# A change to a kernel

A Trainium2 kernel in raw Bass. Each change is traced through the code before it is run; then its result is given, and at the end why.

## The inputs

From the reference program:

~~~python
D_MODEL = 2048
BATCH = 1
SEQ = 256
DEPTH = 1
CHUNK = 64
ROPE_THETA = 10000.0
NORM_EPS = 1e-6
NEG_INF = -1e30
SWA_WINDOW = 128
SWA_WIN_CHUNKS = SWA_WINDOW // CHUNK
SWA_HEADS = 16
SWA_KV_HEADS = 4
SWA_HEAD_DIM = 64
SWA_WIDTH = SWA_HEADS * SWA_HEAD_DIM
MLA_HEADS = 8
MLA_Q_RANK = 512
MLA_KV_RANK = 512
MLA_NOPE_DIM = 128
MLA_ROPE_DIM = 64
MLA_V_DIM = 128
MLA_QK_DIM = MLA_NOPE_DIM + MLA_ROPE_DIM
MLA_WIDTH = MLA_HEADS * MLA_V_DIM
Q_BLOCK = 128
MIX_WIDTH = SWA_WIDTH + MLA_WIDTH
IN_SIZES = (SWA_WIDTH, SWA_KV_HEADS * SWA_HEAD_DIM, SWA_KV_HEADS * SWA_HEAD_DIM,
            MLA_Q_RANK, MLA_KV_RANK, MLA_ROPE_DIM)
IN_COLS = 1024 + 256 + 256 + 512 + 512 + 64
D_FF = 5632
MAX_OFFSET_CHUNKS = 1024
kernel_name = "hybrid_swa_sink_mla_macaron_layer"
_drawn_inputs = setup_inputs
def setup_inputs(seed: int = 0) -> dict:
    key = jax.random.key(seed)
    ks = jax.random.split(key, 32)
    f32 = jnp.float32
    def w(k, shape, fan_in):
        return jax.random.normal(k, shape, f32) * (fan_in ** -0.5)
    def gain(k, n):
        return 1.0 + 0.05 * jax.random.normal(k, (DEPTH, n), f32)
    x = jax.random.normal(ks[0], (BATCH, SEQ, D_MODEL), f32)
    offsets = jax.random.randint(ks[1], (BATCH, 1), 0, MAX_OFFSET_CHUNKS, dtype=jnp.int32) * CHUNK
    positions = (offsets + jnp.arange(SEQ, dtype=jnp.int32)[None, :]).astype(jnp.int32)
    return {
        "x": x,
        "positions": positions,
        "g_pre_ffn1": gain(ks[2], D_MODEL),
        "w_gate1": w(ks[3], (DEPTH, D_MODEL, D_FF), D_MODEL),
        "w_up1": w(ks[4], (DEPTH, D_MODEL, D_FF), D_MODEL),
        "w_down1": w(ks[5], (DEPTH, D_FF, D_MODEL), D_FF),
        "g_post_ffn1": gain(ks[6], D_MODEL),
        "g_pre_mix": gain(ks[7], D_MODEL),
        "w_in": w(ks[8], (DEPTH, D_MODEL, IN_COLS), D_MODEL),
        "attn_sinks": 0.5 * jax.random.normal(ks[9], (DEPTH, SWA_HEADS), f32),
        "g_q_a": gain(ks[10], MLA_Q_RANK),
        "w_q_b": w(ks[11], (DEPTH, MLA_Q_RANK, MLA_HEADS * MLA_QK_DIM), MLA_Q_RANK),
        "g_kv_a": gain(ks[12], MLA_KV_RANK),
        "w_kv_b": w(ks[13], (DEPTH, MLA_KV_RANK, MLA_HEADS * (MLA_NOPE_DIM + MLA_V_DIM)), MLA_KV_RANK),
        "g_out_a": gain(ks[14], SWA_WIDTH),
        "g_out_b": gain(ks[15], MLA_WIDTH),
        "w_out": w(ks[16], (DEPTH, MIX_WIDTH, D_MODEL), MIX_WIDTH),
        "g_post_mix": gain(ks[17], D_MODEL),
        "g_pre_ffn2": gain(ks[18], D_MODEL),
        "w_gate2": w(ks[19], (DEPTH, D_MODEL, D_FF), D_MODEL),
        "w_up2": w(ks[20], (DEPTH, D_MODEL, D_FF), D_MODEL),
        "w_down2": w(ks[21], (DEPTH, D_FF, D_MODEL), D_FF),
        "g_post_ffn2": gain(ks[22], D_MODEL),
        "g_final": gain(ks[23], D_MODEL),
    }
def setup_inputs(seed=0):
    import zlib
    import numpy as np
    out = dict(_drawn_inputs(seed))
    spreads = {}
    factors = {'attn_sinks': 8.0, 'g_post_ffn2': 3.582}
    for name, (base, spread) in spreads.items():
        noise = np.random.default_rng([zlib.crc32(name.encode()), seed]).standard_normal(out[name].shape)
        drawn = base * np.exp(spread * noise) if base else spread * noise
        out[name] = __import__('jax').numpy.asarray(drawn.astype(out[name].dtype))
    for name, factor in factors.items():
        out[name] = (out[name] * factor).astype(out[name].dtype)
    return out
~~~

## The kernel

This version passes the check below. Parts that the changes do not touch are left out, as marked.

~~~python
from contextlib import ExitStack
import numpy as np
import concourse.bass as bass
from concourse import mybir
F32 = mybir.dt.float32
F32R = mybir.dt.float32r
BF16 = mybir.dt.bfloat16
I32 = mybir.dt.int32
ALU = mybir.AluOpType
ACT = mybir.ActivationFunctionType
AX = mybir.AxisListType
P = 128
D = 2048
TOK = 256
NT = TOK // P
FF = 5632
CHUNK = 64
EPS = 1e-6
NEG = -1e30
COLS = 512
KT = 2
SLOTS = 4
KD = D // P
KF = FF // P
UP_UNITS = KD // KT
GU_UNITS = 2 * UP_UNITS
FCH = FF // COLS
DN_UNITS = KF // KT
DCH = D // COLS
QH, KVH, HD = 16, 4, 64
GRP = QH // KVH
MH, NOPE, ROPE_D, VD = 8, 128, 64, 128
QKD = NOPE + ROPE_D
RANK = 512
HALF = HD // 2
SWA_SCALE = HD ** -0.5
MLA_SCALE = QKD ** -0.5
COL_Q, COL_KV, COL_CQ, COL_CKV, COL_KR = 0, 1024, 1536, 2048, 2560
GAINS = [("g_pre_ffn1", 16), ("g_pre_mix", 16), ("g_pre_ffn2", 16), ("g_q_a", 4), ("g_kv_a", 4),
         ("g_out_a", 8), ("g_out_b", 8)]
GAIN_AT = {}
# ... lines 42 to 45 left out
GAIN_ROWS = _n
GAIN_1 = GAINS[0][1]
TWO_PI = 6.2831850
INV_TWO_PI_80 = 192406520023089232379658
INV_TWO_PI = [float(INV_TWO_PI_80 >> at & (1 << 12) - 1) * 2.0 ** (at - 80) for at in (66, 54, 42, 30, 18)]
MIX = {}
def _mix_chunks():
    m = 0
    names = ["q0", "q1", "kv", "kr", "cq", "ckv", "qb0", "qb1", "qb2", "kvb0", "kvb1", "kvb2", "kvb3",
             "oa0", "oa1", "oa2", "oa3", "ob0", "ob1", "ob2", "ob3"]
    for i, name in enumerate(names):
        units = 1 if name == "kr" else (RANK // P // KT if name[:2] in ("qb", "kv") and name[-1].isdigit()
                                        else 4 if name[:2] in ("oa", "ob") else UP_UNITS)
        MIX[name] = dict(first=m, units=units, last=m + units - 1, pair=2 * ((i + 1) % 2), number=i)
        m += units
    return m
MIX_UNITS = _mix_chunks()
GROUPS = [
    ("qa0", 18, 20), ("qa1", 18, 20), ("qa2", 25, 27), ("qa3", 25, 27), ("ka0", 32, 34), ("ka1", 32, 34),
    ("kr", 35, 36), ("s0", 37, 38), ("cq0", 38, 39), ("s1", 39, 40), ("o0", 39, 40), ("cq1", 40, 41),
    ("s2", 41, 42), ("o1", 41, 42), ("s3", 43, 44), ("o2", 43, 44), ("s4", 45, 46), ("o3", 45, 46),
    ("ckv0", 45, 46), ("ckv1", 46, 47), ("s5", 47, 48), ("o4", 47, 48), ("oa0", 48, 49), ("s6", 49, 50),
    ("o5", 49, 50), ("oa1", 50, 51), ("s7", 51, 52), ("o6", 51, 52), ("qn0", 52, 53), ("o7", 53, 54),
    ("oa2", 53, 54), ("qn1", 54, 55), ("oa3", 55, 56), ("qn2", 55, 56), ("qn3", 56, 57), ("kn0", 56, 57),
    ("qr0", 57, 58), ("kn1", 57, 58), ("qr1", 58, 59), ("kn2", 59, 60), ("kn3", 60, 61), ("s8", 62, 63),
    ("s9", 64, 65), ("o8", 64, 65), ("s10", 65, 66), ("s11", 66, 67), ("o9", 66, 67), ("s12", 67, 68),
    ("o10", 67, 68), ("s13", 68, 69), ("o11", 68, 69), ("o12", 69, 70), ("ob0", 69, 70), ("o13", 70, 71),
    ("ob1", 70, 71), ("ob2", 71, 72), ("ob3", 72, 73)]
CUT_GROUPS = [n for n, _, _ in GROUPS if n[:2] in ("cq", "ck", "oa", "ob")]
STEPS = [("swa", s // NT, s % NT) for s in range(KVH * NT)]
STEPS += [("mla", 0, 0), ("mla", 4, 0), ("mla", 0, 1), ("mla", 2, 1), ("mla", 4, 1), ("mla", 6, 1)]
N_SWA = KVH * NT
SCORES_AT = [35, 37, 39, 41, 43, 45, 47, 49, 60, 62, 63, 64, 65, 66]
SOFTMAX_AFTER = [m + 1 for m in SCORES_AT]
def step_shape(s):
    kind, _, t = STEPS[s]
    return (2, 2 * P) if kind == "mla" and t == 1 else (4, P)
PRE = D // P // 2
HID = COLS // P // 2
G_PRE1, G_HID1 = 0, PRE
G_PREM = G_HID1 + HID * FCH
G_MIX = G_PREM + PRE
G_PRE2 = G_MIX + len(GROUPS)
G_HID2 = G_PRE2 + PRE
GROUP = {n: G_MIX + i for i, (n, _, _) in enumerate(GROUPS)}
C_PRE1, C_HID1 = 0, PRE
C_PREM = C_HID1 + HID * FCH
C_MIX = C_PREM + PRE
C_PRE2 = C_MIX + len(CUT_GROUPS)
C_HID2 = C_PRE2 + PRE
CUT = {n: C_MIX + i for i, n in enumerate(CUT_GROUPS)}
ACT_MOVES = {"q0": 12, "q1": 19, "kv": 27, "kr": 28, "qb0": 46, "qb1": 48, "qb2": 50, "kvb0": 52,
             "kvb1": 54, "kvb2": 56, "kvb3": 58, "oa0": 62, "oa1": 66, "oa2": 70, "oa3": 74}
ACT_MOVED = {n: i + 1 for i, n in enumerate(ACT_MOVES)}
DVE_MOVES = {"cq": 36, "ckv": 43, "ob0": 78, "ob1": 82, "ob2": 86}
DVE_MOVED = {"cq": 1, "ckv": 2, "ob0": 3, "ob1": 4, "ob2": 5, "ob3": 6}
RMS = {n: i + 1 for i, n in enumerate(["h1", "y1", "hm", "cq", "ckv", "a", "b", "ym", "h2", "y2", "hf"])}
H_GROUPS_AT = {"h1": {0: (0, 1), 1: (2,), 2: (3,), 3: (4,), 4: (5,), 5: (6,), 6: (7,)},
               "hm": {0: (0, 1), 1: (2, 3), 3: (4, 5), 5: (6, 7)}}
H_MOVED_AFTER = {"h1": {j: (j,) for j in range(8)}, "hm": {2: (0, 1), 3: (2, 3), 4: (4, 5), 5: (6,), 6: (7,)}}
H_SQUARED_AFTER = {7: 0, 8: 1}
RMS_PARTS = {9: (0, 1), 10: (2,), 11: (3,)}
H_GROUPS_AT["h2"], H_MOVED_AFTER["h2"] = H_GROUPS_AT["hm"], H_MOVED_AFTER["hm"]
PRE_GAIN = {"h1": "g_pre_ffn1", "hm": "g_pre_mix", "h2": "g_pre_ffn2"}
ROPED = {"q0": 1, "q1": 2, "ka": 3, "kr": 4, "qb": 5}
# ... lines 111 to 114 left out
    plan, unit, uses, last, slot = {}, 0, [0] * SLOTS, [None] * SLOTS, 0
    for name, layer, length, times in bodies:
        slots = [(slot + j) % SLOTS for j in range(length)]
# ... lines 118 to 130 left out
def build(nc, x, positions, gains, g_post_ffn1, g_post_mix, g_post_ffn2, g_final, w_gate1, w_up1,
          w_down1, w_gate2, w_up2, w_down2, w_in, w_q_b, w_kv_b, w_out, attn_sinks, inv_freq, out):
    ctx = ExitStack()
    with ctx:
        def sb(name, shape, dt=F32):
            return ctx.enter_context(nc.sbuf_tensor(name, shape, dt))
        def overlay(region, *groups):
            made, widest = {}, 0
            for group in groups:
                with ExitStack() as scope:
                    for name, shape, dt in group:
                        made[name] = scope.enter_context(nc.sbuf_tensor(name, shape, dt))
                widest = max(widest, sum(int(np.prod(s[1:])) * (2 if d == BF16 else 4) for _, s, d in group))
            sb(region, [P, widest // 4])
            return made
        def sem(name):
            return ctx.enter_context(nc.semaphore(name))
        h = sb("h", [P, NT, D])
        w_raw = sb("w_raw", [P, SLOTS, KT * COLS])
        w_hi = sb("w_hi", [P, SLOTS, KT * COLS], F32R)
        w_lo = sb("w_lo", [P, SLOTS, KT * COLS], F32R)
        y = sb("y", [P, NT, D])
        glu = sb("glu", [P, 2, COLS])
        ident = sb("ident", [P, P])
        gain = sb("gain", [P, GAIN_ROWS])
        stat = sb("stat", [P, 108])
# ... lines 157 to 165 left out
        xT_hi, xT_lo, post_gain, v_mla, final_gain = (
            two[k] for k in ("xT_hi", "xT_lo", "post_gain", "v_mla", "final_gain"))
# ... lines 168 to 179 left out
        kaT, v_shift, kr, kr_dup, krT, q_rope, qnT, qrT = (
            one[k] for k in ("kaT", "v_shift", "kr", "kr_dup", "krT", "q_rope", "qnT", "qrT"))
# ... lines 182 to 195 left out
        bank = ctx.enter_context(nc.psum_tensor("bank", [P, 8, 512], F32))
        SSQ_Y, SSQ_H, RS_Y, RS_H = 0, 8, 10, 12
        SSQ_C, RS_C = 14, 18
        SSQ_A, RS_A, SSQ_B, RS_B = 22, 24, 26, 28
        MX, NM, DS, SUM_Y = 32, 36, 40, 44
        SUM, ESK, RD = 60, 76, 92
        raw_loaded = [sem(f"raw_loaded{s}") for s in range(SLOTS)]
        hi_ready, lo_ready, units_used = sem("hi_ready"), sem("lo_ready"), sem("units_used")
# ... lines 204 to 210 left out
        group_done, group_hi, group_moved = sem("group_done"), sem("group_hi"), sem("group_moved")
# ... lines 212 to 216 left out
        act_moved, dve_moved, latent_squared = sem("act_moved"), sem("dve_moved"), sem("latent_squared")
# ... lines 218 to 222 left out
        mix0 = plan["mix", 1]["n0"]
# ... lines 224 to 230 left out
        def group_bank(g):
            return 4 + g % 2
        def columns(w, k0, col):
            return w[k0 * P:(k0 + KT) * P, bass.ds(col, COLS)].rearrange("(k p) n -> p k n", p=P)
        def mix_source(name, u):
            if name == "kr":
                return w_in[:, COL_KR:COL_KR + ROPE_D].rearrange("(k p) n -> p k n", p=P)
            j = int(name[-1]) if name[-1].isdigit() else 0
            at = {"q0": COL_Q, "q1": COL_Q + COLS, "kv": COL_KV, "cq": COL_CQ, "ckv": COL_CKV}
            if name in at:
                return columns(w_in, KT * u, at[name])
            if name[:2] == "qb":
                return columns(w_q_b, KT * u, COLS * j)
            if name[:3] == "kvb":
                return columns(w_kv_b, KT * u, COLS * j)
            return columns(w_out, KT * u + (8 if name[:2] == "ob" else 0), COLS * j)
# ... lines 247 to 249 left out
            def load(b, j, source, c=0):
                s, back = b["slots"][j], b["back"][j]
                if back is not None:
                    sp.wait_ge(lo_ready, b["length"] * c + b["n0"] + j - back + 1)
                dst = w_raw[:, s, :].rearrange("p (k n) -> p k n", n=source.shape[2])
                sp.dma_start(dst, source).then_inc(raw_loaded[s], 16)
            def load_x(q):
                cols = slice(COLS * q, COLS * (q + 1))
                sp.dma_start(h[:, :, cols], x[:, cols].rearrange("(t p) n -> p t n", p=P)).then_inc(x_loaded[q], 16)
            def load_gain(i):
                g, n = gains[i]
                at = GAIN_AT[GAINS[i][0]]
                dst = gain_rows_1 if i == 0 else gain_rows_2[at - GAIN_1:at - GAIN_1 + n, :]
                sp.dma_start(dst, g.rearrange("(k p) -> k p", p=P)).then_inc(gains_loaded[min(i, 1)], 16)
# ... lines 264 to 267 left out
                def load_gate_up(b, col, c=0):
                    for j in range(GU_UNITS):
                        load(b, j, columns(w_gate if j < UP_UNITS else w_up, KT * (j % UP_UNITS), col), c)
                        if b["n0"] == 0 and j < 3:
                            load_x(j + 1)
                        if b["n0"] == 0 and 3 <= j < 3 + len(gains) - 1:
                            load_gain(j - 2)
# ... lines 275 to 314 left out
        def _(act):
            def cut_hi(b, j, c=0):
                s, back = b["slots"][j], b["back"][j]
                act.wait_ge(raw_loaded[s], 16 * b["per"][s] * c + 16 * (b["uses"][s] + j // SLOTS + 1))
                if back is not None:
                    act.wait_ge(units_used, b["length"] * c + b["n0"] + j - back + 1)
                nc.scalar.activation(w_hi[:, s, :], w_raw[:, s, :], ACT.Copy).then_inc(hi_ready, 1)
            def group_to_hi(g, dst, g0):
                act.wait_ge(group_done, g + 1)
                for k in range(2):
                    last = nc.scalar.activation(dst[:, k, :], bank[:, group_bank(g), TOK * k:TOK * (k + 1)],
                                                ACT.Copy, scale=gain[:, g0 + k:g0 + k + 1])
                last.then_inc(group_hi, 1)
            def h_to_xT_hi(what, g):
                group_to_hi(pre_group[what] + g, xT_hi[:, 2 * g:2 * g + 2, :], GAIN_AT[PRE_GAIN[what]] + 2 * g)
            def square_h(what, t):
                if what == "h1":
                    for q in range(4):
                        act.wait_ge(x_loaded[q], 16)
                else:
                    act.wait_ge(h_ready, h_count[what] + 4)
                last = nc.scalar.activation(y[:, t, :], h[:, t, :], ACT.Square,
                                            accum_out=stat[:, SSQ_H + t:SSQ_H + t + 1])
                if t == NT - 1:
                    last.then_inc(h_squared, 1)
            def silu(layer, c):
                act.wait_ge(units_used, GU_UNITS * c + up0[layer] + UP_UNITS)
                for t in range(NT):
                    last = nc.scalar.activation(glu[:, t, :], bank[:, t, :], ACT.Silu,
                                                scale=stat[:, RS_H + t:RS_H + t + 1])
                last.then_inc(silu_done, 1)
            def hidden_hi(layer, c):
                for g in range(HID):
                    act.wait_ge(group_done, HID * c + hid_group[layer] + g + 1)
                    src = bank[:, group_bank(hid_group[layer] + g), :].rearrange("p (k t) -> p k t", k=2)
                    nc.scalar.activation(hT_hi[:, bass.ds(4 * c + 2 * g, 2), :], src, ACT.Copy).then_inc(group_hi, 1)
            def square_y(layer, c):
                for t in range(NT):
                    if t == 0:
                        act.wait_ge(y_whole, c + DCH * (layer - 1) + 1)
                    else:
                        act.wait_ge(units_used, DN_UNITS * c + down0[layer] + DN_UNITS)
                    nc.scalar.activation(glu[:, t, :], bank[:, t, :], ACT.Square,
                                         accum_out=stat[:, bass.ds(SSQ_Y + 4 * t + c, 1)]).then_inc(y_squared, 1)
            def square_mix(i):
                act.wait_ge(dve_moved, DVE_MOVED[f"ob{i}"])
                for t in range(NT):
                    last = nc.scalar.activation(pT[:, t, :], glu[:, t, :], ACT.Square,
                                                accum_out=stat[:, SSQ_Y + 4 * t + i:SSQ_Y + 4 * t + i + 1])
                last.then_inc(y_squared, NT)
            def ffn(layer, before_it):
                b = plan["up_first", layer]
                for j in range(GU_UNITS):
# ... lines 368 to 374 left out
                    if j == 12:
                        if layer == 1:
                            act.wait_ge(gain_ready, 2)
                        act.wait_ge(rms_ready, RMS[f"h{layer}"])
                        silu(layer, 0)
                b = plan["up", layer]
# ... lines 381 to 388 left out
                for j in range(DN_UNITS):
# ... lines 390 to 392 left out
                    if j == 10 and layer == 1:
                        act.wait_ge(turns_ready, 1)
                        nc.scalar.activation(sin[:], turn[:, 6], ACT.Sin, scale=TWO_PI)
                        nc.scalar.activation(cos[:], turn[:, 7], ACT.Sin, scale=TWO_PI).then_inc(table_ready, 1)
# ... lines 397 to 402 left out
            def before_ffn1():
                act.wait_ge(gain_ready, 1)
            def before_ffn2():
                square_mix(3)
            def move(name, pieces, rs, need):
                act.wait_ge(units_used, mix0 + MIX[name]["last"] + 1)
                act.wait_ge(rms_ready, RMS[need])
                for t in range(NT):
                    for dst, col, n in pieces(t):
                        last = nc.scalar.activation(dst, bank[:, MIX[name]["pair"] + t, col:col + n], ACT.Copy,
                                                    scale=stat[:, rs + t:rs + t + 1])
                last.then_inc(act_moved, 1)
            def exps(s):
                kind, _, _ = STEPS[s]
                heads, keys = step_shape(s)
                act.wait_ge(max_ready, s + 1)
                if s >= 2:
                    act.wait_ge(group_done, GROUP[f"s{s - 2}"] + 1)
                for i in range(heads):
                    at = keys * (i // 2)
# ... lines 423 to 431 left out
            for j in range(MIX_UNITS):
                cut_hi(b, j)
                if j == 2:
                    square_y(1, DCH - 1)
                for g in H_MOVED_AFTER["hm"].get(j, ()):
                    h_to_xT_hi("hm", g)
                if j in H_SQUARED_AFTER:
                    square_h("hm", H_SQUARED_AFTER[j])
                for name, after in ACT_MOVES.items():
                    if after != j:
                        continue
                    i = int(name[-1]) if name[-1].isdigit() else 0
                    if name in ("q0", "q1"):
                        move(name, lambda t: [(q_raw[:, t, COLS * i:COLS * (i + 1)], 0, COLS)], RS_H, "hm")
                    elif name == "kv":
                        move(name, lambda t: [(kav[:, t, :], 0, COLS)], RS_H, "hm")
                    elif name == "kr":
                        move(name, lambda t: [(kr[:, t, :], 0, ROPE_D)], RS_H, "hm")
                    elif name[:2] == "qb":
                        move(name, lambda t: [(qb[:, t, COLS * i:COLS * (i + 1)], 0, COLS)], RS_C, "cq")
                    elif name[:3] == "kvb":
                        if i == 0:
                            act.wait_ge(scores_done, N_SWA)
                        move(name, lambda t: [(kn[:, t, 2 * i + e, :], 2 * P * e, P) for e in range(2)]
                             + [(v_mla[:, t, 2 * i + e, :], 2 * P * e + P, P) for e in range(2)], RS_C + 2, "ckv")
                    else:
                        if i == 0:
                            act.wait_ge(group_done, GROUP["qr1"] + 1)
                        move(name, lambda t: [(y[:, t, COLS * i:COLS * (i + 1)], 0, COLS)], RS_A, "a")
                if j in (37, 44):
                    i = int(j == 44)
                    act.wait_ge(dve_moved, i + 1)
                    for t in range(NT):
                        col = SSQ_C + 2 * i + t
# ... lines 466 to 482 left out
                if j in (54, 55):
                    t = j - 54
                    act.wait_ge(group_moved, GROUP[f"o{N_SWA - NT + t}"] + 1)
                    last = nc.scalar.activation(square_a[:, t, :], out_a[:, t, :], ACT.Square,
                                                accum_out=stat[:, SSQ_A + t:SSQ_A + t + 1])
                    if t == NT - 1:
                        last.then_inc(o_squared, 1)
                if j in (72, 73):
                    t = j - 72
                    act.wait_ge(group_moved, GROUP[f"o{len(STEPS) - 1}"] + 1)
                    act.wait_ge(scores_done, len(STEPS))
                    last = nc.scalar.activation(square_b[:, t, :], out_b[:, t, :], ACT.Square,
                                                accum_out=stat[:, SSQ_B + t:SSQ_B + t + 1])
# ... lines 496 to 502 left out
            for q in range(4):
                act.wait_ge(h_ready, h_count["hf"] + q + 1)
                for t in range(NT):
                    cols = slice(COLS * q, COLS * (q + 1))
                    last = nc.scalar.activation(y[:, t, cols], h[:, t, cols], ACT.Square,
                                                accum_out=stat[:, SSQ_Y + 4 * t + q:SSQ_Y + 4 * t + q + 1])
            last.then_inc(h_squared, 1)
            act.wait_ge(h_gained, 4)
            act.wait_ge(rms_ready, RMS["hf"])
            for q in range(4):
                cols = slice(COLS * q, COLS * (q + 1))
                nc.scalar.activation(y[:, 1, cols], gained[:, cols], ACT.Copy,
                                     scale=stat[:, RS_H + 1:RS_H + 2]).then_inc(out_ready[1], 1)
        @block.vector
        def _(dve):
            steps = [0]
            def mark(ins):
                steps[0] += 1
                ins.then_inc(dve_step, 1)
            def link(ins):
                mark(ins)
                dve.wait_ge(dve_step, steps[0])
            def cut_lo(b, j, c=0):
                s = b["slots"][j]
                dve.wait_ge(hi_ready, b["length"] * c + b["n0"] + j + 1)
                nc.vector.tensor_tensor(w_lo[:, s, :], w_raw[:, s, :], w_hi[:, s, :].bitcast(F32),
                                        ALU.subtract).then_inc(lo_ready, 1)
            def group_to_lo(g, cut, lo, hi, g0):
                dve.wait_ge(group_hi, cut + 1)
                for k in range(2):
                    last = nc.vector.scalar_tensor_tensor(
                        out=lo[:, k, :], in0=bank[:, group_bank(g), TOK * k:TOK * (k + 1)],
                        scalar=gain[:, g0 + k:g0 + k + 1], in1=hi[:, k, :].bitcast(F32),
                        op0=ALU.mult, op1=ALU.subtract)
                last.then_inc(group_moved, 1)
            def h_to_xT_lo(what, g):
                ks = slice(2 * g, 2 * g + 2)
                group_to_lo(pre_group[what] + g, pre_cut[what] + g, xT_lo[:, ks, :], xT_hi[:, ks, :],
                            GAIN_AT[PRE_GAIN[what]] + 2 * g)
            def inverse_rms(ssq, rs, n, width, factor=1.0, parts=(0, 1, 2, 3)):
                v, vh, r, t = newton[:, 0:n], newton[:, 4:4 + n], stat[:, rs:rs + n], newton[:, 8:8 + n]
                a, e = 1.0 / width / factor ** 2, EPS / factor ** 2
# ... lines 545 to 560 left out
            def rms_of_h(what, parts):
                dve.wait_ge(h_squared, h_squares[what])
                inverse_rms(SSQ_H, RS_H, NT, D, parts=parts)
            def glu_product(layer, c):
                dve.wait_ge(units_used, GU_UNITS * c + up0[layer] + GU_UNITS)
                dve.wait_ge(silu_done, c + FCH * (layer - 1) + 1)
                for t in range(NT):
                    last = nc.vector.scalar_tensor_tensor(
                        out=glu[:, t, :], in0=bank[:, 2 + t, :], scalar=stat[:, RS_H + t:RS_H + t + 1],
                        in1=glu[:, t, :], op0=ALU.mult, op1=ALU.mult)
                last.then_inc(glu_done, 1)
            def hidden_lo(layer, c):
                for g in range(HID):
                    dve.wait_ge(group_hi, HID * c + hid_cut[layer] + g + 1)
                    ks = bass.ds(4 * c + 2 * g, 2)
                    src = bank[:, group_bank(hid_group[layer] + g), :].rearrange("p (k t) -> p k t", k=2)
                    nc.vector.tensor_tensor(hT_lo[:, ks, :], src, hT_hi[:, ks, :].bitcast(F32),
                                            ALU.subtract).then_inc(group_moved, 1)
            def y_times_gain(layer, c):
                dve.wait_ge(post_loaded, 16 if layer == 1 else 48)
                cols = bass.ds(COLS * c, COLS)
                for t in range(NT):
                    dve.wait_ge(y_squared, NT * c + 2 * NT * DCH * (layer - 1) + t + 1)
                    nc.vector.tensor_tensor(y[:, t, cols], bank[:, t, :], post_gain[:, cols],
                                            ALU.mult).then_inc(y_moved, 1)
            def step_of_h(what):
                squares, factor = {"hm": (NT * DCH, 0.5), "h2": (2 * NT * DCH, 1.0), "hf": (3 * NT * DCH, 0.5)}[what]
                dve.wait_ge(y_squared, squares)
                rows = stat[:, SSQ_Y:SSQ_Y + NT * DCH].rearrange("p (t c) -> p t c", t=NT)
                link(nc.vector.tensor_reduce(stat[:, SUM_Y:SUM_Y + NT], rows, AX.X, ALU.add))
                inverse_rms(SUM_Y, RS_Y, NT, D, factor)
                dve.wait_ge(rms_ready, RMS[{"hm": "y1", "h2": "ym", "hf": "y2"}[what]])
            def update_h(q):
                cols = slice(COLS * q, COLS * (q + 1))
                for t in range(NT):
                    last = nc.vector.scalar_tensor_tensor(
                        out=h[:, t, cols], in0=y[:, t, cols], scalar=stat[:, RS_Y + t:RS_Y + t + 1],
                        in1=h[:, t, cols], op0=ALU.mult, op1=ALU.add)
                last.then_inc(h_ready, 1)
            def move_mix(i):
                dve.wait_ge(units_used, mix0 + MIX[f"ob{i}"]["last"] + 1)
                dve.wait_ge(rms_ready, RMS["b"])
                dve.wait_ge(act_moved, ACT_MOVED[f"oa{i}"])
                if i:
                    dve.wait_ge(y_squared, NT * (DCH + i))
# ... lines 606 to 616 left out
            def ffn(layer, before_it):
                b = plan["up_first", layer]
                for j in range(GU_UNITS):
# ... lines 620 to 628 left out
                    if layer == 1 and j == 10:
                        dve.wait_ge(gain_turned, 2)
                        nc.vector.tensor_copy(gain[:, GAIN_1:GAIN_ROWS],
                                              bank[:, 6, 0:GAIN_ROWS - GAIN_1]).then_inc(gain_ready, 1)
                b = plan["up", layer]
                with dve.Fori(0, FCH - 1) as c:
# ... lines 635 to 653 left out
            def before_ffn1():
                dve.wait_ge(gain_turned, 1)
                nc.vector.tensor_copy(gain[:, 0:GAIN_1], bank[:, 7, 0:GAIN_1]).then_inc(gain_ready, 1)
                dve.wait_ge(gain_ready, 1)
            def before_ffn2():
                move_mix(3)
                step_of_h("h2")
            def row_max(s):
# ... lines 662 to 670 left out
                if kind == "swa":
# ... lines 672 to 674 left out
                    nc.vector.tensor_tensor(stat[:, DS:DS + GRP], sink, mx, ALU.subtract)
                    nc.vector.tensor_scalar(stat[:, NM:NM + heads], mx, -1.0, None, ALU.mult).then_inc(max_ready, 1)
                else:
                    nc.vector.tensor_scalar(stat[:, NM:NM + heads], mx, -MLA_SCALE, None, ALU.mult).then_inc(max_ready, 1)
            def move_probabilities(s):
                kind, _, _ = STEPS[s]
                heads, _ = step_shape(s)
                dve.wait_ge(group_done, GROUP[f"s{s}"] + 1)
                if s >= 2:
                    dve.wait_ge(group_done, GROUP[f"o{s - 2}"] + 1)
                nc.vector.tensor_copy(pT[:, s % 2, :], bank[:, group_bank(GROUP[f"s{s}"]), :]).then_inc(group_moved, 1)
                total = stat[:, SUM + 4 * (s % 4):SUM + 4 * (s % 4) + heads]
                dve.wait_ge(exp_done, s + 1)
# ... lines 688 to 693 left out
            def move_output(s):
                kind, a, t = STEPS[s]
                heads, _ = step_shape(s)
                width = HD if kind == "swa" else VD
                g = GROUP[f"o{s}"]
                dve.wait_ge(group_done, g + 1)
                src = bank[:, group_bank(g), 0:heads * width].rearrange("p (i n) -> p i n", n=width)
                rd = stat[:, RD + 4 * (s % 4):RD + 4 * (s % 4) + heads].unsqueeze(2).broadcast_to([P, heads, width])
                at = (GRP * HD if kind == "swa" else VD) * a
                dst = (out_a if kind == "swa" else out_b)[:, t, at:at + heads * width]
                nc.vector.tensor_tensor(dst.rearrange("p (i n) -> p i n", n=width), src, rd, ALU.mult).then_inc(group_moved, 1)
            def move_group(name):
                g = GROUP[name]
                i = int(name[-1]) if name[-1].isdigit() else 0
                if name in CUT:
                    if name[0] == "c":
                        k0, g0, hi, lo = ((0, GAIN_AT["g_q_a"]) if name[1] == "q" else (4, GAIN_AT["g_kv_a"])) + (cT_hi, cT_lo)
                    else:
                        k0, g0, hi, lo = ((0, GAIN_AT["g_out_a"]) if name[1] == "a" else (8, GAIN_AT["g_out_b"])) + (xT_hi, xT_lo)
                    ks = slice(k0 + 2 * i, k0 + 2 * i + 2)
                    group_to_lo(g, CUT[name], lo[:, ks, :], hi[:, ks, :], g0 + 2 * i)
                    return
                dve.wait_ge(group_done, g + 1)
                if name == "kr":
                    nc.vector.tensor_copy(krT[:], bank[:, group_bank(g), 0:TOK]).then_inc(group_moved, 1)
                    return
                if name == "kn0":
                    dve.wait_ge(o_squared, 1)
                dst = {"qa": qaT, "ka": kaT, "qn": qnT, "qr": qrT, "kn": knT}[name[:2]]
                nc.vector.tensor_copy(dst[:, 2 * i:2 * i + 2, :].rearrange("p k t -> p (k t)"),
                                      bank[:, group_bank(g), :]).then_inc(group_moved, 1)
            ffn(1, before_ffn1)
            b = plan["mix", 1]
            MIX_RMS = {38: (latent_squared, 1, SSQ_C, RS_C, RANK), 46: (latent_squared, 2, SSQ_C + 2, RS_C + 2, RANK),
                       57: (o_squared, 1, SSQ_A, RS_A, QH * HD), 74: (o_squared, 2, SSQ_B, RS_B, MH * VD)}
            for j in range(MIX_UNITS):
                cut_lo(b, j)
                if j == 2:
                    step_of_h("hm")
# ... lines 733 to 742 left out
                if j in (DVE_MOVES["cq"], DVE_MOVES["ckv"]):
                    i = int(j == DVE_MOVES["ckv"])
                    name = ("cq", "ckv")[i]
                    dve.wait_ge(units_used, mix0 + MIX[name]["last"] + 1)
                    for t in range(NT):
                        last = nc.vector.tensor_scalar(latent[:, i, t, :], bank[:, MIX[name]["pair"] + t, :],
# ... lines 749 to 781 left out
            for q in range(4):
                cols = slice(COLS * q, COLS * (q + 1))
                nc.vector.scalar_tensor_tensor(out=y[:, 0, cols], in0=h[:, 0, cols], scalar=stat[:, RS_H:RS_H + 1],
                                               in1=final_gain[:, cols], op0=ALU.mult, op1=ALU.mult).then_inc(out_ready[0], 1)
        @block.gpsimd
        def _(pool):
            steps = [0]
            def link(ins):
                steps[0] += 1
                ins.then_inc(pool_step, 1)
                pool.wait_ge(pool_step, steps[0])
            link(nc.gpsimd.memset(ident[:], 0.0))
            nc.gpsimd.affine_select(out=ident[:], in_=ident[:], compare_op=ALU.not_equal, fill=1.0, base=0,
                                    pattern=[[-1, P]], channel_multiplier=1).then_inc(ident_ready, 1)
            pool.wait_ge(rope_loaded, 32)
            pool.wait_ge(h_squared, 1)
            link(nc.gpsimd.tensor_copy(pos_f[:], pos_i[:]))
            angle, high, low, product, near, total = (turn[:, i] for i in range(6))
# ... lines 800 to 804 left out
            link(nc.gpsimd.tensor_tensor(low, angle, high, ALU.subtract))
            def wrap(value, unit):
                link(nc.gpsimd.tensor_scalar(near, value, 1.5 * 2.0 ** 23 * unit, None, ALU.add))
                link(nc.gpsimd.tensor_scalar(near, near, 1.5 * 2.0 ** 23 * unit, None, ALU.subtract))
                link(nc.gpsimd.tensor_tensor(value, value, near, ALU.subtract))
# ... lines 810 to 820 left out
            nc.gpsimd.tensor_copy(turn[:, 7], total).then_inc(turns_ready, 1)
            pool.wait_ge(units_used, mix0)
            link(nc.gpsimd.memset(early[:], 0.0))
            link(nc.gpsimd.memset(early[:, 0:CHUNK], 1.0))
# ... lines 825 to 828 left out
            def rotate(src, dst, t, heads):
                c = cos[:, t, :].unsqueeze(1).broadcast_to([P, heads, HALF])
                s = sin[:, t, :].unsqueeze(1).broadcast_to([P, heads, HALF])
                x1, x2, tmp = src[:, :, 0:HALF], src[:, :, HALF:HD], rope_tmp[:, 0:heads, :]
                nc.gpsimd.tensor_tensor(dst[:, :, 0:HALF], x1, c, ALU.mult)
                link(nc.gpsimd.tensor_tensor(tmp, x2, s, ALU.mult))
                link(nc.gpsimd.tensor_tensor(dst[:, :, 0:HALF], dst[:, :, 0:HALF], tmp, ALU.subtract))
                nc.gpsimd.tensor_tensor(dst[:, :, HALF:HD], x2, c, ALU.mult)
                link(nc.gpsimd.tensor_tensor(tmp, x1, s, ALU.mult))
                return nc.gpsimd.tensor_tensor(dst[:, :, HALF:HD], dst[:, :, HALF:HD], tmp, ALU.add)
            heads_of = lambda a, n: a.rearrange("p (h n) -> p h n", n=n)
            pool.wait_ge(table_ready, 1)
            for i in range(2):
                pool.wait_ge(act_moved, ACT_MOVED[f"q{i}"])
                for t in range(NT):
                    cols = slice(COLS * i, COLS * (i + 1))
                    last = rotate(heads_of(q_raw[:, t, cols], HD), heads_of(q_rot[:, t, cols], HD), t, 8)
                    if t < NT - 1:
                        link(last)
                last.then_inc(roped, 1)
                pool.wait_ge(roped, ROPED[f"q{i}"])
            pool.wait_ge(act_moved, ACT_MOVED["kv"])
            for t in range(NT):
                link(rotate(heads_of(kav[:, t, 0:KVH * HD], HD), ka_dup[:, t, :, 0, :], t, KVH))
                last = nc.gpsimd.tensor_copy(ka_dup[:, t, :, 1, :], ka_dup[:, t, :, 0, :])
            last.then_inc(roped, 1)
            pool.wait_ge(act_moved, ACT_MOVED["kr"])
            for t in range(NT):
                link(rotate(kr[:, t:t + 1, :], kr_dup[:, t, 0:1, :], t, 1))
                last = nc.gpsimd.tensor_copy(kr_dup[:, t, 1, :], kr_dup[:, t, 0, :])
            last.then_inc(roped, 1)
            pool.wait_ge(act_moved, ACT_MOVED["qb2"])
            for t in range(NT):
                src = heads_of(qb[:, t, :], QKD)[:, :, NOPE:QKD]
                last = rotate(src, q_rope[:, t, :, :], t, MH)
                if t < NT - 1:
                    link(last)
            last.then_inc(roped, 1)
            pool.wait_ge(final_loaded, 16)
            for q in range(4):
                pool.wait_ge(h_ready, h_count["hf"] + q + 1)
                cols = slice(COLS * q, COLS * (q + 1))
                nc.gpsimd.tensor_tensor(gained[:, cols], h[:, 1, cols], final_gain[:, cols],
                                        ALU.mult).then_inc(h_gained, 1)
        @block.tensor
        def _(pe):
            def unit(b, j, hi, lo, k0, first, last_one, pair=0, c=0, width=COLS, whole=None, free=None):
                s = b["slots"][j]
                pe.wait_ge(lo_ready, b["length"] * c + b["n0"] + j + 1)
                tiles = KT * COLS // width
                for t in range(NT):
                    if free:
                        pe.wait_ge(free[0], free[1] + t)
                    for k in range(tiles):
                        tok = slice(t * P, (t + 1) * P)
                        a_hi, a_lo = hi[:, k0 + k, tok], lo[:, k0 + k, tok]
                        b_hi, b_lo = (w[:, s, k * width:(k + 1) * width] for w in (w_hi, w_lo))
                        acc = bank[:, pair + t, 0:width]
                        nc.tensor.matmul(acc, a_hi, b_hi, start=first and k == 0, stop=False)
                        nc.tensor.matmul(acc, a_hi, b_lo, start=False, stop=False)
                        last = nc.tensor.matmul(acc, a_lo, b_hi, start=False, stop=last_one and k == tiles - 1)
                    if last_one and whole is not None and t == 0:
                        last.then_inc(whole, 1)
                last.then_inc(units_used, 1)
            def transposes(g, source, c=0, per=0, blocks=4):
                if per or g >= 2:
                    pe.wait_ge(group_moved, per * c + g - 1)
                for n in range(blocks):
                    last = nc.tensor.transpose(bank[:, group_bank(g), P * n:P * (n + 1)], source(n // 2, n % 2), ident[:])
                last.then_inc(group_done, 1)
            def h_group(what, g):
                if what == "h1":
                    pe.wait_ge(x_loaded[g // 2], 16)
                else:
                    pe.wait_ge(h_ready, h_count[what] + g // 2 + 1)
                transposes(pre_group[what] + g, lambda i, t: h[:, t, P * (2 * g + i):P * (2 * g + i + 1)])
            def hidden_groups(layer, c):
                pe.wait_ge(glu_done, c + FCH * (layer - 1) + 1)
                for g in range(HID):
                    transposes(hid_group[layer] + g, lambda i, t: glu[:, t, P * (2 * g + i):P * (2 * g + i + 1)],
                               c=c, per=HID)
            def before_unit(what, j):
                for g in H_GROUPS_AT[what].get(j, ()):
                    h_group(what, g)
                if j < PRE:
                    pe.wait_ge(group_moved, pre_group[what] + j + 1)
            def ffn(layer):
                b = plan["up_first", layer]
                for j in range(GU_UNITS):
                    before_unit(f"h{layer}", j)
                    if layer == 1 and j == 9:
                        n = GAIN_ROWS - GAIN_1
                        pe.wait_ge(gains_loaded[1], 16 * (len(gains) - 1))
                        nc.tensor.transpose(bank[:, 6, 0:n], gain_rows_2, ident[0:n, 0:n]).then_inc(gain_turned, 1)
                    k = j % UP_UNITS
                    unit(b, j, xT_hi, xT_lo, KT * k, k == 0, k == UP_UNITS - 1, pair=2 * (j // UP_UNITS))
# ... lines 925 to 934 left out
                for j in range(DN_UNITS):
                    if j == 3:
                        hidden_groups(layer, FCH - 1)
                    if j == DN_UNITS - 2:
                        pe.wait_ge(group_moved, hid_group[layer] + HID * FCH)
                    unit(b, j, hT_hi, hT_lo, KT * j, j == 0, j == DN_UNITS - 1, whole=y_whole)
                b = plan["down", layer]
# ... lines 942 to 973 left out
            def values(s):
                kind, a, t = STEPS[s]
                heads, keys = step_shape(s)
                g = GROUP[f"o{s}"]
                pe.wait_ge(group_moved, max(g - 1, GROUP[f"s{s}"] + 1))
                for i in range(heads):
                    if kind == "swa":
# ... lines 981 to 990 left out
                    else:
                        for k in range(keys // P):
                            n = P * (i * keys // P + k)
                            last = nc.tensor.matmul(bank[:, group_bank(g), VD * i:VD * (i + 1)], pT[:, s % 2, n:n + P],
                                                    v_mla[:, k, a + i, :], start=k == 0, stop=k == keys // P - 1)
                last.then_inc(group_done, 1)
            def mix_group(name):
                i = int(name[-1]) if name[-1].isdigit() else 0
                g = GROUP[name]
                kind = name.rstrip("0123456789")
                if kind == "qa":
                    pe.wait_ge(roped, ROPED["q0" if i < 2 else "q1"])
                    transposes(g, lambda k, t: q_rot[:, t, P * (2 * i + k):P * (2 * i + k + 1)])
                elif kind == "ka":
                    pe.wait_ge(roped, ROPED["ka"])
                    transposes(g, lambda k, t: ka_dup[:, t, 2 * i + k, :, :].rearrange("p e n -> p (e n)"))
                elif kind == "kr":
                    pe.wait_ge(roped, ROPED["kr"])
                    transposes(g, lambda k, t: kr_dup[:, t, :, :].rearrange("p e n -> p (e n)"), blocks=2)
                elif kind in ("cq", "ckv"):
                    pe.wait_ge(dve_moved, DVE_MOVED[kind])
                    transposes(g, lambda k, t: latent[:, int(kind == "ckv"), t, P * (2 * i + k):P * (2 * i + k + 1)])
                elif kind == "oa":
                    pe.wait_ge(group_moved, GROUP[f"o{2 * i + 1}"] + 1)
                    transposes(g, lambda k, t: out_a[:, t, P * (2 * i + k):P * (2 * i + k + 1)])
                elif kind == "ob":
                    pe.wait_ge(group_moved, GROUP[f"o{N_SWA + 2 + i}"] + 1)
                    transposes(g, lambda k, t: out_b[:, t, P * (2 * i + k):P * (2 * i + k + 1)])
                elif kind == "qn":
                    pe.wait_ge(act_moved, ACT_MOVED["qb2"])
                    transposes(g, lambda k, t: qb[:, t, QKD * (2 * i + k):QKD * (2 * i + k) + NOPE])
                elif kind == "qr":
                    pe.wait_ge(roped, ROPED["qb"])
                    transposes(g, lambda k, t: q_rope[:, t, 4 * i + 2 * k:4 * i + 2 * k + 2, :].rearrange("p h n -> p (h n)"))
                elif kind == "kn":
                    pe.wait_ge(act_moved, ACT_MOVED[f"kvb{i}"])
                    transposes(g, lambda k, t: kn[:, t, 2 * i + k, :])
                elif kind == "s":
# ... lines 1029 to 1033 left out
            def mixer():
# ... lines 1035 to 1038 left out
                for name, chunk in MIX.items():
                    for u in range(chunk["units"]):
# ... lines 1041 to 1045 left out
                        for s, at in enumerate(SCORES_AT):
                            if at == m:
                                if s == 0:
                                    pe.wait_ge(masks_ready, 1)
                                    pe.wait_ge(group_moved, GROUP["ka1"] + 1)
                                if s == 1:
                                    pe.wait_ge(v_shifted, 32)
                                if s >= N_SWA:
                                    pe.wait_ge(group_moved, GROUP["kn1" if s == N_SWA else "kn3"] + 1)
                                scores(s)
                        if u == 0 and chunk["number"] >= 2:
                            pe.wait_ge(*moved[names[chunk["number"] - 2]])
                        if name[:2] == "qb":
                            if u == 0:
                                pe.wait_ge(group_moved, GROUP["cq1"] + 1)
                            hi, lo, k0 = cT_hi, cT_lo, KT * u
                        elif name[:3] == "kvb":
                            if u == 0:
                                pe.wait_ge(group_moved, GROUP["ckv1"] + 1)
                            hi, lo, k0 = cT_hi, cT_lo, 4 + KT * u
                        elif name[:2] in ("oa", "ob"):
                            if name[-1] == "0":
                                pe.wait_ge(group_moved, GROUP[f"{name[:2]}{u}"] + 1)
                            hi, lo, k0 = xT_hi, xT_lo, KT * u + (8 if name[:2] == "ob" else 0)
                        else:
                            hi, lo, k0 = xT_hi, xT_lo, KT * u
                        unit(b, m, hi, lo, k0, u == 0, u == chunk["units"] - 1, pair=chunk["pair"],
                             width=ROPE_D if name == "kr" else COLS)
            pe.wait_ge(ident_ready, 1)
            pe.wait_ge(gains_loaded[0], 16)
            nc.tensor.transpose(bank[:, 7, 0:GAIN_1], gain_rows_1, ident[0:GAIN_1, 0:GAIN_1]).then_inc(gain_turned, 1)
            ffn(1)
            mixer()
            ffn(2)
_INS = ["x", "positions", "g_pre_ffn1", "w_gate1", "w_up1", "w_down1", "g_post_ffn1", "g_pre_mix", "w_in",
        "attn_sinks", "g_q_a", "w_q_b", "g_kv_a", "w_kv_b", "g_out_a", "g_out_b", "w_out", "g_post_mix",
        "g_pre_ffn2", "w_gate2", "w_up2", "w_down2", "g_post_ffn2", "g_final"]
def kernel(**inputs):
    import concourse.bacc as bacc
    from concourse.bass_utils import run_bass_kernel_spmd
    nc = bacc.Bacc("TRN2", target_bir_lowering=False, num_devices=1)
    arrays, ap = {}, {}
    for name in _INS:
# ... lines 1089 to 1091 left out
        ap[name] = nc.dram_tensor(f"in_{name}", a.shape, mybir.dt.from_np(a.dtype), kind="ExternalInput").ap()
    freq = np.power(10000.0, -np.arange(HALF) / HALF).astype(np.float32)
    arrays["inv_freq"] = freq
    inv_freq = nc.dram_tensor("inv_freq", freq.shape, F32, kind="ExternalInput").ap()
    out = nc.dram_tensor("out", (TOK, D), F32, kind="ExternalOutput").ap()
# ... lines 1097 to 1102 left out
~~~

## The check

Each version is built for the chip and then run in the instruction-level simulator with its race detector on. The run must end, and the outputs must be finite and agree with the reference within bounds. A version can fail by a data race, a semaphore race, a deadlock, NaN or inf, wrong values, a read of memory that it has not written, or a refusal by the build. The simulator fills memory that was never written with NaN and refuses most reads of bytes that still belong to an earlier tile. The race detector takes semaphore waits and drains, with what follows from them, as order. Queue order serves between TensorE's matmuls and transposes, except in the row-tile case below; on another engine it does not order a compute instruction's write after an earlier compute instruction's read, whatever the distance. It also counts as data races, when nothing orders them, two engines on one PSUM bank and 32-partition quadrant, reads included; two matmuls from different row tiles of one tiling mode into one bank and quadrant; and two Pool instructions in which different Q7 cores both read or both write the same 16 partitions, the cores being counted from each operand's start partition. A wait on an engine's compute instruction covers its earlier compute instructions. Most reads of SBUF or PSUM bytes last written under another tensor's name are refused, padding included.

## Change 1, to the kernel above

~~~diff
--- before.py
+++ after.py
@@ -61,7 +61,7 @@
     return m
 MIX_UNITS = _mix_chunks()
 GROUPS = [
-    ("qa0", 18, 20), ("qa1", 18, 20), ("qa2", 25, 27), ("qa3", 25, 27), ("ka0", 32, 34), ("ka1", 32, 34),
+    ("qa0", 18, 20), ("qa1", 18, 20), ("qa2", 25, 27), ("qa3", 25, 27), ("kx", 31, 33), ("ka0", 32, 34), ("ka1", 32, 34),
     ("kr", 35, 36), ("s0", 37, 38), ("cq0", 38, 39), ("s1", 39, 40), ("o0", 39, 40), ("cq1", 40, 41),
     ("s2", 41, 42), ("o1", 41, 42), ("s3", 43, 44), ("o2", 43, 44), ("s4", 45, 46), ("o3", 45, 46),
     ("ckv0", 45, 46), ("ckv1", 46, 47), ("s5", 47, 48), ("o4", 47, 48), ("oa0", 48, 49), ("s6", 49, 50),
@@ -446,7 +446,9 @@
                     elif name == "kv":
                         move(name, lambda t: [(kav[:, t, :], 0, COLS)], RS_H, "hm")
                     elif name == "kr":
-                        move(name, lambda t: [(kr[:, t, :], 0, ROPE_D)], RS_H, "hm")
+                        act.wait_ge(units_used, mix0 + MIX[name]["last"] + 1)
+                        nc.scalar.activation(krT[0:ROPE_D, :], bank[0:ROPE_D, MIX[name]["pair"], 0:TOK],
+                                             ACT.Copy).then_inc(act_moved, 1)
                     elif name[:2] == "qb":
                         move(name, lambda t: [(qb[:, t, COLS * i:COLS * (i + 1)], 0, COLS)], RS_C, "cq")
                     elif name[:3] == "kvb":
@@ -714,6 +716,12 @@
                     group_to_lo(g, CUT[name], lo[:, ks, :], hi[:, ks, :], g0 + 2 * i)
                     return
                 dve.wait_ge(group_done, g + 1)
+                if name == "kx":
+                    for t in range(NT):
+                        last = nc.vector.tensor_scalar(kr[:, t, :], bank[:, group_bank(g), ROPE_D * t:ROPE_D * (t + 1)],
+                                                       stat[:, RS_H + t:RS_H + t + 1], None, ALU.mult)
+                    last.then_inc(group_moved, 1)
+                    return
                 if name == "kr":
                     nc.vector.tensor_copy(krT[:], bank[:, group_bank(g), 0:TOK]).then_inc(group_moved, 1)
                     return
@@ -852,7 +860,7 @@
                 link(rotate(heads_of(kav[:, t, 0:KVH * HD], HD), ka_dup[:, t, :, 0, :], t, KVH))
                 last = nc.gpsimd.tensor_copy(ka_dup[:, t, :, 1, :], ka_dup[:, t, :, 0, :])
             last.then_inc(roped, 1)
-            pool.wait_ge(act_moved, ACT_MOVED["kr"])
+            pool.wait_ge(group_moved, GROUP["kx"] + 1)
             for t in range(NT):
                 link(rotate(kr[:, t:t + 1, :], kr_dup[:, t, 0:1, :], t, 1))
                 last = nc.gpsimd.tensor_copy(kr_dup[:, t, 1, :], kr_dup[:, t, 0, :])
@@ -872,23 +880,32 @@
                                         ALU.mult).then_inc(h_gained, 1)
         @block.tensor
         def _(pe):
-            def unit(b, j, hi, lo, k0, first, last_one, pair=0, c=0, width=COLS, whole=None, free=None):
+            def unit(b, j, hi, lo, k0, first, last_one, pair=0, c=0, whole=None, free=None):
                 s = b["slots"][j]
                 pe.wait_ge(lo_ready, b["length"] * c + b["n0"] + j + 1)
-                tiles = KT * COLS // width
                 for t in range(NT):
                     if free:
                         pe.wait_ge(free[0], free[1] + t)
-                    for k in range(tiles):
+                    for k in range(KT):
                         tok = slice(t * P, (t + 1) * P)
                         a_hi, a_lo = hi[:, k0 + k, tok], lo[:, k0 + k, tok]
-                        b_hi, b_lo = (w[:, s, k * width:(k + 1) * width] for w in (w_hi, w_lo))
-                        acc = bank[:, pair + t, 0:width]
+                        b_hi, b_lo = (w[:, s, k * COLS:(k + 1) * COLS] for w in (w_hi, w_lo))
+                        acc = bank[:, pair + t, :]
                         nc.tensor.matmul(acc, a_hi, b_hi, start=first and k == 0, stop=False)
                         nc.tensor.matmul(acc, a_hi, b_lo, start=False, stop=False)
-                        last = nc.tensor.matmul(acc, a_lo, b_hi, start=False, stop=last_one and k == tiles - 1)
+                        last = nc.tensor.matmul(acc, a_lo, b_hi, start=False, stop=last_one and k == KT - 1)
                     if last_one and whole is not None and t == 0:
                         last.then_inc(whole, 1)
+                last.then_inc(units_used, 1)
+            def rope_key(b, m, pair):
+                s = b["slots"][m]
+                pe.wait_ge(lo_ready, b["n0"] + m + 1)
+                acc = bank[0:ROPE_D, pair, 0:TOK]
+                for k in range(KD):
+                    b_hi, b_lo = (w[:, s, k * ROPE_D:(k + 1) * ROPE_D] for w in (w_hi, w_lo))
+                    nc.tensor.matmul(acc, b_hi, xT_hi[:, k, :], start=k == 0, stop=False)
+                    nc.tensor.matmul(acc, b_hi, xT_lo[:, k, :], start=False, stop=False)
+                    last = nc.tensor.matmul(acc, b_lo, xT_hi[:, k, :], start=False, stop=k == KD - 1)
                 last.then_inc(units_used, 1)
             def transposes(g, source, c=0, per=0, blocks=4):
                 if per or g >= 2:
@@ -1004,6 +1021,13 @@
                 elif kind == "ka":
                     pe.wait_ge(roped, ROPED["ka"])
                     transposes(g, lambda k, t: ka_dup[:, t, 2 * i + k, :, :].rearrange("p e n -> p (e n)"))
+                elif kind == "kx":
+                    pe.wait_ge(act_moved, ACT_MOVED["kr"])
+                    pe.wait_ge(group_moved, g - 1)
+                    for t in range(NT):
+                        last = nc.tensor.transpose(bank[:, group_bank(g), ROPE_D * t:ROPE_D * (t + 1)],
+                                                   krT[0:ROPE_D, t * P:(t + 1) * P], ident[0:ROPE_D, 0:ROPE_D])
+                    last.then_inc(group_done, 1)
                 elif kind == "kr":
                     pe.wait_ge(roped, ROPED["kr"])
                     transposes(g, lambda k, t: kr_dup[:, t, :, :].rearrange("p e n -> p (e n)"), blocks=2)
@@ -1069,8 +1093,10 @@
                             hi, lo, k0 = xT_hi, xT_lo, KT * u + (8 if name[:2] == "ob" else 0)
                         else:
                             hi, lo, k0 = xT_hi, xT_lo, KT * u
-                        unit(b, m, hi, lo, k0, u == 0, u == chunk["units"] - 1, pair=chunk["pair"],
-                             width=ROPE_D if name == "kr" else COLS)
+                        if name == "kr":
+                            rope_key(b, m, chunk["pair"])
+                        else:
+                            unit(b, m, hi, lo, k0, u == 0, u == chunk["units"] - 1, pair=chunk["pair"])
             pe.wait_ge(ident_ready, 1)
             pe.wait_ge(gains_loaded[0], 16)
             nc.tensor.transpose(bank[:, 7, 0:GAIN_1], gain_rows_1, ident[0:GAIN_1, 0:GAIN_1]).then_inc(gain_turned, 1)
~~~

### Trace

1. Diff inventory.
- `GROUPS` gains `("kx", 31, 33)` between `qa3` and `ka0`, so later group numbers and `group_bank` parities shift by one.
- The ACT `kr` move becomes one copy of `bank[0:64, pair, 0:256]` into `krT[0:64, :]`, still adding 1 to `act_moved`.
- DVE `move_group` gains a `kx` branch: two `tensor_scalar` from the group bank into `kr`, scaled by `RS_H`, adding 1 to `group_moved`.
- Pool waits on `group_moved` instead of `act_moved` before rotating `kr`.
- PE `unit` loses `width`; `rope_key` is new (bank `pair`, partitions 0-63, 256 columns, `units_used`).
- PE `mix_group` gains `kx`: two transposes of `krT`, adding to `group_done`.
- `mixer` calls `rope_key` for `kr`.

2. Numbers. q0 has m 0-7, q1 8-15, kv 16-23, kr 24, cq 25-32, ckv 33-40. Pairs are q0 2, q1 0, kv 2, kr 0, cq 2, ckv 0. PRE is 8, HID 2 and FCH 11, so G_HID1=8, G_PREM=30 and G_MIX=38. Then qa0..qa3 = 38..41, kx = 42 (bank 4), ka0 = 43 (bank 5), ka1 = 44 (bank 4), kr = 45, s0 = 46. "kx" does not begin with cq, ck, oa or ob, so `CUT_GROUPS` and the `group_hi` counts are unchanged.

3. Does `rope_key` compute the right product? The kr load has source [P, 16, 64], which fills 1024 words. Trip k=0 takes words 0:64, k=7 takes 448:512, k=15 takes 960:1024, all inside the slot. Stationary `b_hi` is [128, 64] and moving `xT_hi[:, k, :]` is [128, 256], so `lhsT.T @ rhs` is [64, 256]: the key transposed. The three terms w_hi·x_hi, w_hi·x_lo and w_lo·x_hi are those of the old code. `start` is true only on the first matmul, and 256 fp32 words is half a bank. Values agree.

4. Operand order and accumulation bits. The output occupies quadrants 0 and 1 of bank 0. The first matmul's flag clears the whole bank in those quadrants, and no other group is open there. ckv later writes bank 0 with its own `start`, over all quadrants. K=128 means no row tiling; M=64 starts at partition 0. The Trainium skill gives no rule against an fp32r output narrower than 128 partitions and in fact describes M=70 clearing by written quadrant.

5. Is bank 0 free at m=24? kr is chunk number 3, so `pe.wait_ge(*moved[names[chunk["number"] - 2]])` runs for q1. The definition of `moved` is left out, but the printed use is unchanged. While ACT reads bank 0, PE is on cq in banks 2 and 3; ckv at m=33 waits on `moved` for kr, the increment that ACT still gives fourth. Bank 1 is simply unused by kr now.

6. Weights and inputs of `rope_key`: `pe.wait_ge(lo_ready, b["n0"] + m + 1)` covers both `w_lo` and, through DVE's own `hi_ready` wait, `w_hi`. All eight hm groups of `xT` were awaited by `before_unit`-style waits or by q0's units; part of that is in left-out mixer lines that the diff does not alter. The `units_used` increment sits on the last matmul, and matmuls complete in order, so slot reuse is covered.

7. ACT copy. It waits for `units_used >= mix0 + 25`, which is unit 24. The dropped `rms_ready` wait matters only if RS_H is read, and this copy has no scale. `act_moved` stays q0 1, q1 2, kv 3, kr 4. The write into `krT` now comes near step 28 rather than the DVE copy near 36. Does `krT` alias something still alive? Its overlay groups are left out. The earlier FFN PE reads are finished by `units_used`, and `kr`, listed beside it, was already written at 28; no printed line shows a conflict.

8. kx on PE. `pe.wait_ge(act_moved, 4)` orders the copy before the transposes. `group_moved >= 41` means group 40 (qa2, bank 4) has been moved. Input is [64, 128], identity [64, 64], output [128, 64], at columns 0:64 and 64:128: token-major, as `kr[:, t, :]` needs. Both use row start 0. Could a K=64 tile race with a full-height one in bank 4? The earlier user is closed by `group_moved`, and the next, ka1 = 44, waits for 43, which is kx moved. The dtype of `krT` is left out; it receives plain copies of fp32 PSUM.

9. DVE kx. It waits for `group_done >= 43`. RS_H was written by DVE itself; is a completed write guaranteed? PE's kx follows ACT's fourth move, which follows q0's `rms_ready` wait, so the chain covers it. RS_H is not rewritten until h2. One PSUM input, one pointer scalar and an SBUF output are legal for VectorE. The increment is on the second instruction, covering the first.

10. Second write of `krT`. DVE's `kr` branch writes `krT[:]` after `group_done >= 46`. PE issued kx before that, and PE had waited for ACT's copy, so both the overwrite of ACT's bytes and the overwrite after the transpose's read are ordered. Scores then read 128 partitions written by DVE under the same name.

11. Pool. It waits for `group_moved >= 43`. Only DVE increments that semaphore in the printed code, in group order, so 43 means kx. The rotation of ka precedes this wait, so roped reaches 3 without kx. Then kr_dup gives roped 4 for PE's kr at 35. The old `act_moved` wait is implied by the chain.

12. Could the new dependency deadlock? PE at 31 needs ACT past 28, which needs unit 24: available. At 32, ka0 needs `group_moved >= 42` (qa3, DVE step 27), and ka1 needs 43, which DVE gives only after `cut_lo(33)`. That needs ACT's `cut_hi(33)`. With four slots, its reuse wait concerns unit 29, already finished before PE reaches 32, and the load needs `lo_ready` of 29. kx's own `group_done` came at 31. So DVE reaches 33 while PE stands at 32. No printed ACT or DVE wait in steps 29-33 needs unit 32; cq's move is at 36. ACT's fragments that are left out are not altered.

13. Does the parity shift break anything? Mixer groups wait for `g - 1`, meaning that the previous user of the same bank has moved. `values` uses `max(g - 1, ...)`, s0 and later follow names. In FFN 2, G_HID2 changes parity, but `group_bank(hid_group[layer] + g)` is evaluated with the same base on PE, ACT and DVE, and HID * c is even. G_PRE2 derives from `len(GROUPS)`. The waits for `GROUP["ka1"]`, `o7`, `qr1` and the rest go by name.

14. Dispatch. "kx" ends in no digit, so i = 0 and `rstrip` leaves "kx"; the branch precedes the generic dictionary in `move_group`. The loops over `GROUPS` are left out; the issue steps 25, 31, 32 and move steps 27, 33, 34 stay monotone. All printed `unit` callers are free of `width` after the edit.

15. Weighing. No fault was found. The riskiest access is the early ACT write of `krT` and its later overwrite by DVE; the overwrite is closed by `dve.wait_ge(group_done, g + 1)` over PE's `pe.wait_ge(act_moved, ACT_MOVED["kr"])`. What remains is the unseen overlay placement and the narrower fp32r matmul. The forecast is a pass.

Verdict before the run: it passes the check (chance of passing: 82 in 100).

### Result

The version passed the check.

## Why change 1 passed

A near version deadlocked:

~~~text
DeadlockException: Deadlock detected!
simulate(): machine quiescent with 58 timeline(s) still parked — deadlock:
  core 0 I-1603: parked on SemWait { wait: SyncWait { sync_type: semaphore, id: 106, ant_name: Some("units_used"), wait_mode: sem_ge_imm, wait_value: Some(296), wait_reg: None }, receive_overhead_ns: 8 }
  core 0 I-3007: parked on SemWait { wait: SyncWait { sync_type: semaphore, id: 124, ant_name: Some("group_done"), wait_mode: sem_ge_imm, wait_value: Some(45), wait_reg: None }, receive_overhead_ns: 7 }
[cut]
~~~

From that version to this one:

~~~diff
--- before.py
+++ after.py
@@ -62,6 +62,5 @@
 MIX_UNITS = _mix_chunks()
 GROUPS = [
-    ("qa0", 18, 20), ("qa1", 18, 20), ("qa2", 25, 27), ("qa3", 25, 27), ("ka0", 32, 34), ("ka1", 32, 34),
-    ("kx", 31, 33),
+    ("qa0", 18, 20), ("qa1", 18, 20), ("qa2", 25, 27), ("qa3", 25, 27), ("kx", 31, 33), ("ka0", 32, 34), ("ka1", 32, 34),
     ("kr", 35, 36), ("s0", 37, 38), ("cq0", 38, 39), ("s1", 39, 40), ("o0", 39, 40), ("cq1", 40, 41),
     ("s2", 41, 42), ("o1", 41, 42), ("s3", 43, 44), ("o2", 43, 44), ("s4", 45, 46), ("o3", 45, 46),
~~~

Groups are numbered by their place in `GROUPS`, and the same numbers are the thresholds of `group_done` and `group_moved`. The order of the list must therefore match the order of issue. The code decides this.

Here `("kx", 31, 33)` stands after `qa3` and before `ka0`, at 32. With `G_MIX` = 38, `kx` is 42, `ka0` 43 and `ka1` 44. At 31 the PE's `pe.wait_ge(group_moved, g - 1)` asks for 41, met once `qa2` is moved. `ka1` asks for 43, the move of `kx` itself.

The near version lists `kx` after `ka1`, so `ka0` is 42, `ka1` 43 and `kx` 44, yet its step is still 31. Its wait becomes 43, which needs `ka0` moved, but `ka0` comes later on the same PE queue. Only `qa3` (41) has been moved, so the count stays at 42.

The message fits. `group_done` >= 45 is `dve.wait_ge(group_done, g + 1)` for group 44. `units_used` >= 296 is 32 past `mix0`: 16·11 + 22·4 = 264 units in the first FFN. It therefore asks for unit 31, before which the PE stopped. That waiter is likely ACT's reuse wait for a weight slot. The PE's own park lies in the cut part, and the dispatch loops are left out.

On a chip. No chip run of this version is shown, and a pass in the simulator leaves that open.

The trace in hindsight. The forecast was right. Step 12 decided it, with step 14: it recounts `ka0` needing 42 and `ka1` needing 43, shows that DVE reaches 33 while the PE stands at 32, and step 14 checks that steps 25, 31, 32 and 27, 33, 34 rise with the group numbers. That is the property the near version breaks. Step 15 ranked the early write of `krT` above it. Step 7 rested on the left-out overlay groups, step 5 on the left-out `moved`, step 6 partly on mixer lines, and step 14 on unseen loops. The pass settles, in the simulator, the doubts over the overlay placement and the 64-partition fp32r output.

To carry over. When an entry is added to a list whose index serves as a semaphore threshold, check that its place in the list agrees with its issue and move steps, and compute the first wait of the new entry and of its next two neighbours.
